# A change to a kernel

A Trainium2 kernel in Tile for eight cores. Each change is traced through the code before it is run; then its result is given, and at the end why.

## The inputs

From the reference program:

~~~python
D_MODEL = 1024
BATCH = 1
SEQ = 2048
DEPTH = 1
HEAD_DIM = 64
D_DIFF = D_MODEL // 2
D_DIL = D_MODEL - D_DIFF
DIFF_V_DIM = 2 * HEAD_DIM
N_HEADS_DIFF = D_DIFF // DIFF_V_DIM
N_HEADS_DIL = D_DIL // HEAD_DIM
D_MIX = D_DIFF + D_DIL
D_IN = 3 * D_DIFF + 3 * D_DIL
DIL_PATTERNS = ((128, 1), (512, 4), (2048, 16))
DIL_BLOCK = 64
Q_BLOCK = 128
D_FF = 4 * D_MODEL
D_PLE = 256
ROPE_THETA = 10000.0
NORM_EPS = 1e-6
SUBLN_EPS = 1e-5
NEG_INF = -1e30
kernel_name = "hybrid_diffattn_dilated_encoder_layer"
_drawn_inputs = setup_float32
def setup_float32(seed: int = 0) -> dict:
    key = jax.random.key(0)
    ks = jax.random.split(key, 20)
    f32 = jnp.float32
    nrm = lambda k, shape, s: jax.random.normal(k, shape, f32) * s
    gain = lambda k, shape: 1.0 + 0.05 * jax.random.normal(k, shape, f32)
    return {
        "x": jax.random.normal(ks[0], (BATCH, SEQ, D_MODEL), f32),
        "p": jax.random.normal(ks[1], (DEPTH, BATCH, SEQ, D_PLE), f32),
        "w_in": nrm(ks[2], (DEPTH, D_MODEL, D_IN), D_MODEL ** -0.5),
        "w_out": nrm(ks[3], (DEPTH, D_MIX, D_MODEL), D_MIX ** -0.5),
        "g_mix": gain(ks[4], (DEPTH, D_MODEL)),
        "lambda_q1": nrm(ks[5], (DEPTH, HEAD_DIM), 0.1),
        "lambda_k1": nrm(ks[6], (DEPTH, HEAD_DIM), 0.1),
        "lambda_q2": nrm(ks[7], (DEPTH, HEAD_DIM), 0.1),
        "lambda_k2": nrm(ks[8], (DEPTH, HEAD_DIM), 0.1),
        "g_subln": gain(ks[9], (DEPTH, DIFF_V_DIM)),
        "g_mlp": gain(ks[10], (DEPTH, D_MODEL)),
        "w_up": nrm(ks[11], (DEPTH, D_MODEL, D_FF), D_MODEL ** -0.5),
        "w_down": nrm(ks[12], (DEPTH, D_FF, D_MODEL), 0.5 * D_FF ** -0.5),
        "g_ple": gain(ks[13], (DEPTH, D_MODEL)),
        "w_ple_gate": nrm(ks[14], (DEPTH, D_MODEL, D_MODEL), D_MODEL ** -0.5),
        "w_ple_proj": nrm(ks[15], (DEPTH, D_PLE, D_MODEL), D_PLE ** -0.5),
        "g_final": gain(ks[16], (D_MODEL,)),
    }
def setup_float32(seed=0):
    import zlib
    import numpy as np
    out = dict(_drawn_inputs(seed))
    spreads = {}
    factors = {'lambda_q1': 8.0, 'lambda_k2': 3.149, 'g_ple': 7.338}
    for name, (base, spread) in spreads.items():
        noise = np.random.default_rng([zlib.crc32(name.encode()), seed]).standard_normal(out[name].shape)
        drawn = base * np.exp(spread * noise) if base else spread * noise
        out[name] = __import__('jax').numpy.asarray(drawn.astype(out[name].dtype))
    for name, factor in factors.items():
        out[name] = (out[name] * factor).astype(out[name].dtype)
    return out
def setup_inputs():
    return {k: jnp.asarray(v).astype(jnp.bfloat16) for k, v in setup_float32(0).items()}
~~~

## The kernel

This version passes the check below. Parts that the changes do not touch are left out, as marked.

~~~python
import math
import numpy as np
import ml_dtypes
import concourse.bass as bass
import concourse.tile as tile
from concourse import mybir
from concourse.replica_groups import get_cc_xor_peer_info
BF = mybir.dt.bfloat16
F = mybir.dt.float32
ACT = mybir.ActivationFunctionType
ALU = mybir.AluOpType
AX = mybir.AxisListType
RG = [list(range(8))]
S = 2048
D = 1024
def input_shard_spec():
    return {
        "x": (None, ("core_a", "core_b", "hbm"), None),
        "p": (None, None, ("core_a", "core_b", "hbm"), None),
    }
def _tables():
    bf = ml_dtypes.bfloat16
# ... lines 23 to 27 left out
    big = np.float32(3.3e38)
# ... lines 29 to 43 left out
def kernel(tc, ins, outs):
# ... lines 45 to 52 left out
    KB = 1024
    from contextlib import ExitStack
    with ExitStack() as st:
        ov = st.enter_context(tc.sbuf_pool(name="ov", bufs=1))
        sb = st.enter_context(tc.sbuf_pool(name="sb", bufs=1))
        wk = st.enter_context(tc.sbuf_pool(name="wk", bufs=2))
        sm = st.enter_context(tc.sbuf_pool(name="sm", bufs=4))
        pb = st.enter_context(tc.psum_pool(name="pb", bufs=4))
        po = st.enter_context(tc.psum_pool(name="po", bufs=4))
        dr = st.enter_context(tc.tile_pool(name="dr", bufs=1, space=bass.MemoryType.DRAM))
        def after(inst, prev):
            tc.add_manual_dep(
                inst.ins, prev.ins.name,
                mybir.DependencyInfo(mybir.DependencyClass.NoSync, mybir.DependencyReason.DATA), reason="order")
        loads = []
        def wload(out, in_):
            i = nc.sync.dma_start(out=out, in_=in_)
            loads.append(i)
            if len(loads) > 2:
                tc.add_manual_dep(
                    i.ins, loads[-3].ins.name,
                    mybir.DependencyInfo(mybir.DependencyClass.Sync, mybir.DependencyReason.DATA),
                    reason="bounded prefetch",
                )
            return i
        xin = sb.tile([128, 2, D], BF, name="xin")
        for c in range(2):
            nc.sync.dma_start(out=xin[:, c, :], in_=ins["x"][0, 128 * c:128 * c + 128, :])
        misc = sb.tile([128, 1280], BF, name="misc")
        nc.scalar.dma_start(out=misc[:, 0:128], in_=misc_d[:, 0:128])
        ident, m16, ma = misc[:, 0:128], misc[:, 128:256], misc[:, 256:1280]
        growa = ov.tile([8, 128], BF, name="growa", offset=121 * KB)
        grow = ov.tile([32, 128], BF, name="grow", offset=122 * KB)
        nc.vector.memset(grow[:], 0.0)
        nc.scalar.dma_start(out=growa[:], in_=ins["g_mix"][0, :].rearrange("(k p) -> k p", p=128))
        cs = ov.tile([128, 2, 256], BF, name="cs", offset=123 * KB)
# ... lines 89 to 91 left out
        for i, (n, c0) in enumerate(order):
            t = ov.tile([128, 8, 512], BF, name=f"win_{n}", offset=8 * KB * i)
# ... lines 94 to 99 left out
        lamv = ov.tile([128, 4, 64], BF, name="lamv", offset=117 * KB)
        for i, n in enumerate(["lambda_q1", "lambda_q2", "lambda_k1", "lambda_k2"]):
            nc.sync.dma_start(out=lamv[:, i, :], in_=ins[n][0, :].partition_broadcast(128))
        gfin = sb.tile([128, D], BF, name="gfin")
        nc.sync.dma_start(out=gfin[:], in_=ins["g_final"][:].partition_broadcast(128))
        prow = ov.tile([128, 2, 256], BF, name="prow", offset=116 * KB)
        nc.sync.dma_start(out=prow[:], in_=ins["p"][0, 0].rearrange("(c p) e -> p c e", c=2))
        RX, RO, R4 = 128 * KB, 136 * KB, 64 * KB
        o = RO
        def at(shape, name, dt=BF, **kw):
            nonlocal o
            t = ov.tile(shape, dt, name=name, offset=o, **kw)
            n = 2 if dt == BF else 4
            for d in shape[1:]:
                n *= d
            o += (n + 31) // 32 * 32 * kw.get("bufs", 1)
            return t
# ... lines 117 to 126 left out
        rVd = at([128, 16, 66], "rVd")
        Kd = at([66, 2560], "Kd")
        Qd = at([66, 2048], "Qd")
# ... lines 130 to 134 left out
        rK = at([66, 8, 2, 256], "rK")
        rQ = at([66, 8, 2, 2, 64], "rQ")
        rV = at([128, 8, 2, 130], "rV")
        o_pt = max(o, 116 * KB)
        assert o_pt + 12 * KB <= RX, o
        zt = ov.tile([128, 2, 64], BF, name="zt", offset=120 * KB)
        nc.vector.memset(zt[:], 0.0)
        vpad = dr.tile([2560, 64], BF, name="vpad")
# ... lines 143 to 148 left out
        w_ple = ov.tile([128, 2, D], BF, name="w_ple_s", offset=RX + 4 * KB)
        wload(w_ple[:], ins["w_ple_proj"][0].rearrange("(k p) n -> p k n", p=128))
        wtab = ov.tile([128, 3968], BF, name="wtab", offset=0)
        wload(wtab[:], win_d[:, :])
        nc.vector.memset(sV[:, :, :, 128:130], 1.0)
        def late_consts(after):
            def ms(ap, v):
                i = nc.gpsimd.memset(ap, v)
                tc.add_manual_dep(
                    i.ins, after.ins.name,
                    mybir.DependencyInfo(mybir.DependencyClass.Sync, mybir.DependencyReason.DATA), reason="norm first")
# ... lines 160 to 168 left out
        gcol = sb.tile([128, 32], F, name="gcol")
        gsub = sb.tile([128, 1], F, name="gsub")
        neglam = sb.tile([128, 1], F, name="neglam")
        def gains(src, lo, n):
            gps = po.tile([128, 32], BF, name="one")
            nc.tensor.transpose(gps[:, 0:n], src[0:n, :], ident[0:n, 0:n])
            nc.vector.tensor_copy(gcol[:, lo:lo + n], gps[:, 0:n])
        def late_gains():
            gains(grow, 8, 24)
            nc.vector.tensor_scalar(gsub[:], gcol[:, 24:25], 1.0 - (0.8 - 0.6), None, op0=ALU.mult)
            lamp = ov.tile([128, 2, 64], F, name="lamp", offset=118 * KB)
            nc.vector.tensor_tensor(lamp[:], lamv[:, 0:2, :], lamv[:, 2:4, :], op=ALU.mult)
            lams = sb.tile([128, 2], F, name="lams")
            nc.vector.tensor_reduce(lams[:], lamp[:], axis=AX.X, op=ALU.add)
            lame = sb.tile([128, 2], F, name="lame")
            nc.scalar.activation(lame[:], lams[:], ACT.Exp)
            lam_init = 0.8 - 0.6 * math.exp(0.0)
            nc.vector.scalar_tensor_tensor(neglam[:], lame[:, 1:2], -lam_init, lame[:, 0:1], op0=ALU.add, op1=ALU.subtract)
        warm = ov.tile([128, 512], BF, name="warm", offset=114 * KB + 512)
        nc.vector.memset(warm[:], 0.0)
        wps = po.tile([128, 512], F, name="one")
# ... lines 190 to 192 left out
        mhalf = sb.tile([128, 4], F, name="mhalf")
        nc.vector.memset(mhalf[:], -0.5)
        def rsqrt(out, in_, eps, n):
            t = sm.tile([128, n], F, name=f"rs_in{n}")
            nc.gpsimd.tensor_scalar(t[:], in_, eps, None, op0=ALU.add)
            nc.gpsimd.tensor_tensor(out, t[:], mhalf[:, 0:n], op=ALU.pow)
        xT = ov.tile([128, 8, 256], BF, name="xT", offset=RX)
        rx = sb.tile([128, 2], F, name="rx")
        for c in range(2):
            for n in range(2):
                tp = po.tile([128, 4, 128], BF, name="one")
# ... lines 204 to 208 left out
        ssx = sm.tile([128, 2], F, name="ssx")
        for c in range(2):
            junk = ov.tile([128, D], BF, name="junk_in", offset=124 * KB)
            nc.scalar.activation(junk[:], xin[:, c, :], ACT.Square, scale=1.0 / math.sqrt(D), accum_out=ssx[:, c:c + 1])
        rsqrt(rx[:], ssx[:], 1e-6, 2)
        rhi = sm.tile([128, 2], BF, name="rhi")
        nc.vector.tensor_copy(rhi[:], rx[:])
        rlo = sm.tile([128, 2], BF, name="rlo")
        nc.vector.tensor_tensor(rlo[:], rx[:], rhi[:], op=ALU.subtract)
        rbc = po.tile([128, 2, 128], F, name="one")
# ... lines 219 to 221 left out
        cs2 = sb.tile([128, 2, 256], BF, name="cs2")
# ... lines 223 to 226 left out
        ones2 = sb.tile([128, 2], BF, name="ones2")
# ... lines 228 to 231 left out
        def rope_block(wt):
            i = ropen[0] % 2
            ropen[0] += 1
            raw = ov.tile([128, 4, 256], BF, name=f"raw{ropen[0]}", offset=(48 + 8 * i) * KB)
            sw = ov.tile([128, 4, 256], BF, name=f"sw{ropen[0]}", offset=(50 + 8 * i) * KB)
            m1 = ov.tile([128, 4, 256], BF, name=f"m1{ropen[0]}", offset=(52 + 8 * i) * KB)
            m2 = ov.tile([128, 4, 256], BF, name=f"m2{ropen[0]}", offset=(54 + 8 * i) * KB)
            for hh in range(2):
                e = slice(2 * hh, 2 * hh + 2)
                ps = pb.tile([128, 2, 256], F, name="big")
# ... lines 242 to 245 left out
                sq = ov.tile([128, 2, 256], BF, name="sq", offset=126 * KB, bufs=2)
# ... lines 247 to 254 left out
        def a2a(dst, src, pattern):
            with tc.collective(replica_groups=RG, shared_outs=[dst], sems=1) as cc:
                (recv,) = cc.sems
                inc = cc.remote_dma_broadcast_einops(dst, src, remote_sem=recv, rearrange=pattern)
                cc.wait_inc(recv, inc, acquire=[dst])
        PAT = "R p S f -> S p R f"
# ... lines 261 to 267 left out
        def norm_cols(sq, i):
            for b in range(2):
                for c in range(2):
                    nc.tensor.matmul(nps[0][:, c, 2 * (2 * i + b):2 * (2 * i + b) + 2], sq[:, b, 128 * c:128 * c + 128], ones2[:],
                                     start=True, stop=True)
        def norm_flags():
            nm = sm.tile([128, 2], F, name="nm")
            nc.vector.tensor_reduce(nm[:], nps[0][:], axis=AX.X, op=ALU.max)
            nc.vector.tensor_tensor(nm[:], nm[:], rx[:], op=ALU.mult)
            nmb = sm.tile([128, 2], F, name="nmb")
            nc.vector.tensor_tensor(nmb[:], nm[:], rx[:], op=ALU.mult)
            nc.vector.tensor_copy(sVd[:, :, :, 64], nmb[:].unsqueeze(1).broadcast_to([128, 8, 2]))
            nc.vector.tensor_copy(sVd[:, :, :, 65], nmb[:].unsqueeze(1).broadcast_to([128, 8, 2]))
        def v_block(wt, evac):
            for c in range(2):
                ps = po.tile([128, 512], F, name="one")
                for k in range(8):
                    nc.tensor.matmul(ps[:], xT[:, k, 128 * c:128 * c + 128], wt[:, k, :], start=(k == 0), stop=(k == 7))
                evac(c, ps)
        with tc.collective(replica_groups=RG, shared_outs=[dK, dQ, dKg, dQg, dV, dVg], sems=6) as cc:
            incs = {}
            def send(i, dst, src):
                incs[i] = cc.remote_dma_broadcast_einops(dst, src, remote_sem=cc.sems[i], rearrange=PAT)
            def wait(i, dst):
                cc.wait_inc(cc.sems[i], incs[i], acquire=[dst])
            nps[0] = po.tile([128, 2, 32], F, name="one")
            m1, m2 = rope_block(win["kd"])
            sK5 = sK[:].rearrange("p (h u) m r -> p h u m r", u=2)
            for m in range(2):
                q = slice(64 * m, 64 * m + 64)
                nc.vector.tensor_tensor(sK5[:, :, 0, m, :], m1[q], m2[q], op=ALU.add)
            nc.vector.tensor_copy(sK5[:, :, 1, :, :], sK5[:, :, 0, :, :])
            send(0, dK, sK[:].rearrange("p s m r -> p s (m r)"))
            late_consts(raws[0])
            m1, m2 = rope_block(win["qd"])
            for m in range(2):
                q = slice(64 * m, 64 * m + 64)
                for c in range(2):
                    v1 = m1[q, :, 128 * c:128 * c + 128].rearrange("p h (u i) -> p h u i", u=2)
                    v2 = m2[q, :, 128 * c:128 * c + 128].rearrange("p h (u i) -> p h u i", u=2)
                    ov_ = sQ[:, :, m, c, :].rearrange("p (h u) i -> p h u i", u=2)
                    nc.vector.tensor_tensor(ov_, v1, v2, op=ALU.add)
            send(1, dQ, sQ[:].rearrange("p s m c i -> p s (m c i)"))
            for i, n, dst, rdst in ((2, "kg", sDk, dKg), (3, "qg", sDq, dQg)):
                m1, m2 = rope_block(win[n])
                d4 = dst[:].rearrange("p (b u) r -> p b u r", u=2)
                for u in range(2):
                    q = slice(64 * u, 64 * u + 64)
                    nc.vector.tensor_tensor(d4[:, :, u, :], m1[q], m2[q], op=ALU.add)
                send(i, rdst, dst[:])
            norm_flags()
            wait(0, dK)
            wait(1, dQ)
            vdl = []
            v_block(win["vg"], lambda c, ps: nc.scalar.activation(
                sVd[:, :, c, 0:64], ps[:].rearrange("p (h d) -> p h d", h=8), ACT.Copy, scale=rx[:, c:c + 1]))
            send(5, dVg, sVd[:].rearrange("p s c d -> p s (c d)"))
            v_block(win["vd"], lambda c, ps: vdl.append(nc.scalar.activation(
                sV[:, :, c, 0:128].rearrange("p (h u) d -> p h u d", u=2),
                ps[:].rearrange("p (h d) -> p h d", h=4).unsqueeze(2).broadcast_to([128, 4, 2, 128]), ACT.Copy, scale=rx[:, c:c + 1])))
            send(4, dV, sV[:].rearrange("p s c d -> p s (c d)"))
            wait(2, dKg)
            wait(3, dQg)
            wait(5, dVg)
            wait(4, dV)
        nc.gpsimd.dma_start(out=vpad[256:2304, :].rearrange("(t p) d -> p t d", p=128), in_=rVd[:, :, 0:64])
        nc.gpsimd.dma_start(out=V16[:, :, 0:64], in_=vpad[256:2304, :].rearrange("(p r) d -> p r d", r=16))
        for r in range(4):
            nc.gpsimd.dma_start(out=V4[:, :, r, 0:64], in_=vpad[:, :].rearrange("(j p r) d -> p j r d", p=128, r=4)[:, :, r, :])
        nc.gpsimd.dma_start(out=V1[:, :, 0:64], in_=vpad[192:192 + 17 * 128, :].rearrange("(j p) d -> p j d", p=128))
        late_gains()
        pT = sb.tile([128, 2, 256], BF, name="pT")
        tp = po.tile([128, 2, 256], BF, name="one")
        for c in range(2):
            for k in range(2):
                nc.tensor.transpose(tp[:, k, 128 * c:128 * c + 128], prow[:, c, 128 * k:128 * k + 128], ident)
        nc.scalar.copy(pT[:], tp[:])
        def ple_proj(c):
            ple[c] = sb.tile([128, D], BF, name=f"ple{c}")
            for n in range(2):
                ps = pb.tile([128, 512], F, name="big")
                for k in range(2):
                    nc.tensor.matmul(ps[:], pT[:, k, 128 * c:128 * c + 128], w_ple[:, k, 512 * n:512 * n + 512], start=(k == 0), stop=(k == 1))
                nc.scalar.copy(ple[c][:, 512 * n:512 * n + 512], ps[:])
        ple = [None, None]
        ple_proj(0)
        ple_proj(1)
        w_gate = sb.tile([128, 8, D], BF, name="w_gate_s")
        for hh in range(2):
            i_ = wload(w_gate[:, 4 * hh:4 * hh + 4, :], ins["w_ple_gate"][0, 512 * hh:512 * hh + 512, :].rearrange("(k p) n -> p k n", p=128))
            if hh == 0:
                tc.add_manual_dep(
                    i_.ins, vdl[-1].ins.name,
                    mybir.DependencyInfo(mybir.DependencyClass.Sync, mybir.DependencyReason.DATA), reason="exchange first")
        w_out = ov.tile([128, 8, D], BF, name="w_out_s", offset=RO)
        for hh in range(2):
            wload(w_out[:, 4 * hh:4 * hh + 4, :], ins["w_out"][0, 512 * hh:512 * hh + 512, :].rearrange("(k p) n -> p k n", p=128))
        w_up = []
        for i in range(8):
            t = ov.tile([128, 8, 512], BF, name=f"w_up{i}", offset=8 * KB * i)
            w_up.append(t)
            wload(t[:], ins["w_up"][0, :, 512 * i:512 * i + 512].rearrange("(k p) n -> p k n", p=128))
        LIM = 480.0
        fm = sm.tile([128, 1], BF, name="fm")
        nc.vector.tensor_reduce(fm[:], rVd[:, :, 64], axis=AX.X, op=ALU.max)
        fT = po.tile([1, 128], BF, name="one")
        nc.tensor.transpose(fT[:], fm[:], ident)
        f1 = sm.tile([1, 1], F, name="f1")
        nc.vector.tensor_reduce(f1[:], fT[:], axis=AX.X, op=ALU.max)
        fi = sm.tile([1, 1], mybir.dt.int32, name="fi")
        nc.vector.tensor_scalar(fi[:], f1[:], LIM, None, op0=ALU.is_gt)
        ET = mybir.EngineType
        unsafe = nc.values_load(fi[0:1, 0:1], engines=[ET.PE, ET.DVE], min_val=0, max_val=1)
        with tc.If(unsafe > 0):
            tmp = ov.tile([128, 512], F, name="wtmp", offset=o_pt + 8 * KB)
            qc = ov.tile([64, 128], BF, name="qc", offset=o_pt + 10 * KB)
            mx = ov.tile([128, 32, 4], F, name="mx", offset=o_pt + 10 * KB + 256)
            for m in range(2):
                for c in range(2):
                    for qt in range(4):
                        nc.vector.tensor_copy(qc[:].rearrange("p (s i) -> p s i", s=2), rQ[0:64, 2 * qt:2 * qt + 2, m, c, :])
                        for g in range(4):
                            ps = pb.tile([128, 512], F, name="big")
                            nc.tensor.matmul(ps[:].rearrange("p (a r) -> p a r", a=2), qc[:], rK[0:64, 2 * g:2 * g + 2, m, :], start=True, stop=True)
                            nc.vector.tensor_reduce(mx[:, 8 * m + 4 * c + qt, g:g + 1], ps[:], axis=AX.X, op=ALU.max)
            for qt in range(16):
                for g in range(4):
                    ps = pb.tile([128, 512], F, name="big")
                    nc.tensor.matmul(ps[:], Qd[0:64, 128 * qt:128 * qt + 128], Kd[0:64, 256 + 512 * g:768 + 512 * g], start=True, stop=True)
                    w0 = 1920 - 128 * qt + 512 * g
                    nc.vector.tensor_tensor(tmp[:], ps[:], wtab[:, w0:w0 + 512], op=ALU.min)
                    nc.vector.tensor_reduce(mx[:, 16 + qt, g:g + 1], tmp[:], axis=AX.X, op=ALU.max)
            m1_ = ov.tile([128, 32], F, name="m1_", offset=o_pt + 10 * KB + 768)
            nc.vector.tensor_reduce(m1_[:], mx[:], axis=AX.X, op=ALU.max)
            mhl = ov.tile([128, 2, 32], BF, name="mhl", offset=o_pt + 10 * KB + 896)
            nc.vector.tensor_scalar(mhl[:, 0, :], m1_[:], -1.0, None, op0=ALU.mult)
            nc.vector.scalar_tensor_tensor(mhl[:, 1, :], m1_[:], -1.0, mhl[:, 0, :], op0=ALU.mult, op1=ALU.subtract)
            z = ov.tile([128, 66], BF, name="z", offset=o_pt + 11 * KB)
            nc.vector.memset(z[:], 0.0)
            for i in range(32):
                nc.vector.tensor_copy(z[:, 64:66], mhl[:, :, i])
                row = po.tile([66, 128], F, name="one")
                nc.tensor.matmul(row[:], z[:], ident, start=True, stop=True)
                if i < 16:
                    m, c, qt = i // 8, i // 4 % 2, i % 4
                    nc.vector.tensor_copy(rQ[64:66, 2 * qt:2 * qt + 2, m, c, :], row[64:66, :].rearrange("p (s i) -> p s i", s=2))
                else:
                    nc.vector.tensor_copy(Qd[64:66, 128 * (i - 16):128 * (i - 16) + 128], row[64:66, :])
        rO = []
        last_so = [None]
        pending = []
        mix_in = []
        def diff_attn(c, hook=None):
            accs = [po.tile([128, 3, 129], F, name="one") for _ in range(3)]
            for a in accs:
                nc.vector.memset(a[:], 0.0)
            def acc(i):
                return accs[i // 3][:, i % 3, :]
            for t in range(16):
                if hook is not None:
                    hook(t)
                r, j = t // 2, t % 2
                pts = []
                for m in range(2):
                    sp = pb.tile([128, 512], F, name="big")
                    mm = nc.tensor.matmul(
                        sp[:].rearrange("p (s i) -> p s i", s=8),
                        rK[:, r, m, 128 * j:128 * j + 128], rQ[:, :, m, c, :], start=True, stop=True)
                    if m == 0 and pending:
                        after(mm, pending.pop(0))
                    pt = ov.tile([128, 512], BF, name="pt", offset=o_pt, bufs=8)
                    nc.scalar.activation(pt[:], sp[:], ACT.Exp, scale=0.125)
                    pts.append(pt)
                for qt in range(4):
                    for m in range(2):
                        nc.tensor.matmul(
                            acc(2 * qt + m), pts[m][:, 128 * qt:128 * qt + 128], rV[:, r, j, 0:129],
                            start=False, stop=(t == 15), skip_group_check=True)
            aS = ov.tile([128, 9, 129], F, name=f"aS{c}", offset=RX if c == 0 else 99 * KB)
            for b in range(3):
                n = 3 if b < 2 else 2
                if b == 1:
                    e_ = nc.vector.tensor_copy(aS[:, 3 * b:3 * b + n, :], accs[b][:, 0:n, :])
                else:
                    nc.scalar.copy(aS[:, 3 * b:3 * b + n, :], accs[b][:, 0:n, :])
            if mix_in:
                after(e_, mix_in[-1])
            return aS
        def diff_norm(c, aS):
            rl = sm.tile([128, 9], F, name="rl")
            nc.vector.reciprocal(rl[:, 0:8].unsqueeze(2), aS[:, 0:8, 128:129])
            rl2 = sm.tile([128, 4], F, name="rl2")
            nc.vector.tensor_scalar(rl2[:], rl[:, 0:8].rearrange("p (q m) -> p q m", m=2)[:, :, 1], neglam[:], None, op0=ALU.mult)
            od = ov.tile([128, 4, 128], F, name="od", offset=o_pt + 8 * KB)
            ss = sm.tile([128, 4], F, name="ss4")
            for qt in range(4):
                t2 = wk.tile([128, 128], F, name="t2")
                nc.vector.tensor_scalar(t2[:], aS[:, 2 * qt + 1, 0:128], rl2[:, qt:qt + 1], None, op0=ALU.mult)
                nc.vector.scalar_tensor_tensor(od[:, qt, :], aS[:, 2 * qt, 0:128], rl[:, 2 * qt:2 * qt + 1], t2[:], op0=ALU.mult, op1=ALU.add)
                junk = wk.tile([128, 128], BF, name="junk128", bufs=1)
                nc.scalar.activation(junk[:], od[:, qt, :], ACT.Square, scale=1.0 / math.sqrt(128.0), accum_out=ss[:, qt:qt + 1])
            rs = sm.tile([128, 4], F, name="rs4")
            rsqrt(rs[:], ss[:], 1e-5, 4)
            on = ov.tile([128, 4, 128], BF, name="on", offset=o_pt + 10 * KB)
            nc.vector.tensor_tensor(on[:], od[:], rs[:].unsqueeze(2).broadcast_to([128, 4, 128]), op=ALU.mult)
            tp = po.tile([128, 512], BF, name="one")
            for qt in range(4):
                nc.tensor.transpose(tp[:, 128 * qt:128 * qt + 128], on[:, qt, :], ident)
            so = ov.tile([128, 8, 64], BF, name="so", offset=o_pt + 11 * KB)
            last_so[0] = nc.vector.tensor_scalar(so[:].rearrange("p s i -> p (s i)"), tp[:], gsub[:], None, op0=ALU.mult)
            ro = sb.tile([128, 8, 64], BF, name=f"ro{c}")
            a2a(ro[:], so[:], "R p S f -> S p R f")
            rO.append(ro)
        def dil_attn(mid):
            acc = [po.tile([128, 512], F, name="one") for _ in range(4)]
            for a in acc:
                nc.vector.memset(a[:], 0.0)
            def kslice(c0, step):
                return Kd[:, c0:c0 + 127 * step + 1:step]
            def qslice(c0, step, n):
                return Qd[:, c0:c0 + (n - 1) * step + 1:step]
# ... lines 489 to 495 left out
            for rho in range(4):
                for js in ((0, 4, 1), (2, 3)):
                    g = []
                    for j in js:
                        q0 = 0 if j == 0 else 128 * (j - 1)
                        n = 128 if j in (0, 4) else 256
                        g.append((rho + 512 * j, 4, rho + 4 * q0, n, V4[:, j, rho, :]))
                    tiles.append((4, g))
            for g in [[e0, e1, mids[0]]] + [mids[i:i + 2] for i in range(1, 15, 2)]:
                tiles.append((1, [(k + off1, s, q, n, v) for (k, s, q, n, v) in g]))
            last = len(tiles) - 1
            for ti, (dil, g) in enumerate(tiles):
                if ti == 6:
                    mid()
                sp = pb.tile([128, 512], F, name="big")
                col = 0
                cols = []
                for (k0, s, q0, n, v) in g:
                    nc.tensor.matmul(sp[:, col:col + n], kslice(k0, s), qslice(q0, s, n), start=True, stop=True)
                    cols.append(col)
                    col += n
                assert col == 512
                pt_ = ov.tile([128, 512], BF, name="pt", offset=o_pt, bufs=8)
                pt = pt_[:]
                nc.scalar.activation(pt, sp[:], ACT.Exp, scale=0.125)
                if dil == 16:
                    mask = m16.unsqueeze(1).broadcast_to([128, 4, 128])
                    pv = pt.rearrange("p (a b) -> p a b", a=4)
                elif len(g) == 3:
                    mask, pv = ma[:, 0:512], pt
                else:
                    mask = ma[:, 256:512].unsqueeze(1).broadcast_to([128, 2, 256])
                    pv = pt.rearrange("p (a b) -> p a b", a=2)
                nc.vector.tensor_tensor(pv, pv, mask, op=ALU.min)
                for (k0, s, q0, n, v), c0 in zip(g, cols):
                    if dil == 16:
                        for b in range(4):
                            nc.tensor.matmul(acc[b][:, q0:q0 + 31 * 16 + 1:16], v, pt[:, c0 + 32 * b:c0 + 32 * b + 32],
                                             start=False, stop=(ti == last), skip_group_check=True)
                    elif dil == 4:
                        for a in range(n // 128):
                            b = (q0 + 4 * 128 * a) // 512
                            rho = q0 % 4
                            nc.tensor.matmul(acc[b][:, rho:rho + 127 * 4 + 1:4], v, pt[:, c0 + 128 * a:c0 + 128 * a + 128],
                                             start=False, stop=(ti == last), skip_group_check=True)
                    else:
                        if q0 // 512 == (q0 + n - 1) // 512:
                            pieces = [(0, n)]
                        else:
                            pieces = [(0, 128), (128, 128)]
                        for (a, w) in pieces:
                            b, x0 = (q0 + a) // 512, (q0 + a) % 512
                            nc.tensor.matmul(acc[b][:, x0:x0 + w], v, pt[:, c0 + a:c0 + a + w],
                                             start=False, stop=(ti == last), skip_group_check=True)
            sD = ov.tile([64, 8, 256], BF, name="sDo", offset=R4)
            dN = ov.tile([128, 2, 512], F, name="dN", offset=RX)
            dL = ov.tile([128, 2, 512], F, name="dL", offset=RX + 4 * KB)
            for b in range(4):
                q = slice(64 * (b // 2), 64 * (b // 2) + 64)
                nc.scalar.copy(dN[q, b % 2, :], acc[b][0:64, :])
                nc.vector.tensor_copy(dL[q, b % 2, :], acc[b][64:128, :])
            mixD = sb.tile([128, 4, 256], BF, name="mixD")
            def finish():
                for j in range(2):
                    rl = ov.tile([128, 512], F, name="rlD", offset=o_pt + 8 * KB)
                    nc.vector.reciprocal(rl[:], dL[:, j, :])
                    for u in range(2):
                        q = slice(64 * u, 64 * u + 64)
                        b = 2 * u + j
                        nc.vector.tensor_tensor(sD[:, 2 * b:2 * b + 2, :].rearrange("p s r -> p (s r)"), dN[q, j, :], rl[q], op=ALU.mult)
                rD = ov.tile([64, 8, 256], BF, name="rDo", offset=R4 + 4 * KB)
                a2a(rD[:], sD[:], "R p S f -> S p R f")
                r4 = rD[:].rearrange("p (j u) r -> p j u r", u=2)
                nc.vector.tensor_copy(mixD[0:64], r4[:, :, 0, :])
                mix_in.append(nc.vector.tensor_copy(mixD[64:128], r4[:, :, 1, :]))
            return mixD, finish
        h = [None, None]
        hT = [None, None]
        uT = [None, None]
        def transpose_half(hb, n, gbase, dst):
            tp = po.tile([128, 4, 128], BF, name="one")
            for k in range(4):
                mm = nc.tensor.transpose(tp[:, k, :], hb[:, 128 * k:128 * k + 128], ident)
            g = gcol[:, gbase + 4 * n:gbase + 4 * n + 4].unsqueeze(2).broadcast_to([128, 4, 128])
            nc.vector.tensor_tensor(dst[:, 4 * n:4 * n + 4, :], tp[:], g, op=ALU.mult)
            return mm
        r2 = [None, None]
        def out_half(c, n):
            if n == 0:
                h[c] = sb.tile([128, D], F, name=f"h{c}")
                hT[c] = wk.tile([128, 8, 128], BF, name="hT")
            ps = po.tile([128, 512], F, name="one")
            for k in range(8):
                lhsT = rO[c][:, 2 * k:2 * k + 2, :].rearrange("p s i -> p (s i)") if k < 4 else mixD[:, k - 4, 128 * c:128 * c + 128]
                mm = nc.tensor.matmul(ps[:], lhsT, w_out[:, k, 512 * n:512 * n + 512], start=(k == 0), stop=(k == 7))
            s_ = slice(512 * n, 512 * n + 512)
            hb = wk.tile([128, 512], BF, name="hb")
            nc.vector.tensor_tensor(hb[:], ps[:], xin[:, c, s_], op=ALU.add)
            nc.vector.tensor_tensor(h[c][:, s_], ps[:], xin[:, c, s_], op=ALU.add)
            return mm, transpose_half(hb, n, 8, hT[c])
        def sumsq(c):
            ss = sm.tile([128, 2], F, name="ss2")
            for n in range(2):
                junk = wk.tile([128, 512], BF, name="junk512", bufs=1)
                nc.scalar.activation(junk[:], h[c][:, 512 * n:512 * n + 512], ACT.Square, scale=1.0 / math.sqrt(D), accum_out=ss[:, n:n + 1])
            return ss
        def out_norm(c):
            ss = sumsq(c)
            t = sm.tile([128, 1], F, name="r2in")
            nc.vector.tensor_scalar(t[:], ss[:, 0:1], ss[:, 1:2], 1e-6, op0=ALU.add, op1=ALU.add)
            r2[c] = sb.tile([128, 1], F, name=f"r2_{c}")
            nc.vector.reciprocal(r2[c][:], t[:])
        def up(c, mid=None, at=4):
            uT[c] = ov.tile([128, 32, 128], BF, name=f"uT{c}", offset=RX if c == 0 else RO)
            for f in range(8):
                if f == at and mid is not None:
                    mid()
                ps = po.tile([128, 4, 128], F, name="one")
                for b in range(4):
                    for k in range(8):
                        nc.tensor.matmul(ps[:, b, :], w_up[f][:, k, 128 * b:128 * b + 128], hT[c][:, k, :], start=(k == 0), stop=(k == 7))
                rl = wk.tile([128, 4, 128], BF, name="relu")
                nc.scalar.activation(rl[:], ps[:], ACT.Relu)
                nc.vector.tensor_tensor(uT[c][:, 4 * f:4 * f + 4, :], rl[:], rl[:], op=ALU.mult)
        DN = list(range(8, 16)) + list(range(0, 8)) + list(range(16, 32))
        hT2 = [None, None]
        gps_ = [None, None]
        rg = [None, None]
        def rstd_row(c):
            ss = sumsq(c)
            t = sm.tile([128, 1], F, name="rgin")
            nc.gpsimd.tensor_scalar(t[:], ss[:, 0:1], ss[:, 1:2], 1e-6, op0=ALU.add, op1=ALU.add)
            r = sm.tile([128, 1], F, name="rg")
            nc.gpsimd.tensor_tensor(r[:], t[:], mhalf[:, 0:1], op=ALU.pow)
            return r
        def down(c):
            hT2[c] = wk.tile([128, 8, 128], BF, name="hT")
            for n in range(2):
                ps = pb.tile([128, 512], F, name="big")[:]
                for k in DN:
                    nc.tensor.matmul(ps, uT[c][:, k, :], w_dn[k // 4][:, k % 4, 512 * n:512 * n + 512], start=(k == DN[0]), stop=(k == DN[-1]))
                s_ = slice(512 * n, 512 * n + 512)
                hb = wk.tile([128, 512], BF, name="hb")
                nc.vector.scalar_tensor_tensor(hb[:], ps, r2[c][:], h[c][:, s_], op0=ALU.mult, op1=ALU.add)
                if n == 0:
                    transpose_half(hb, n, 16, hT2[c])
                nc.vector.scalar_tensor_tensor(h[c][:, s_], ps, r2[c][:], h[c][:, s_], op0=ALU.mult, op1=ALU.add)
            rg[c] = rstd_row(c)
            return lambda: transpose_half(hb, 1, 16, hT2[c])
        def gate_mm(c, kk):
            if kk == 0:
                gps_[c] = [po.tile([128, 512], F, name="one") for n in range(2)]
            if True:
                for n in range(2):
                    for k in range(4 * kk, 4 * kk + 4):
                        nc.tensor.matmul(gps_[c][n][:], hT2[c][:, k, :], w_gate[:, k, 512 * n:512 * n + 512],
                                         start=(k == 0), stop=(k == 7))
        def gate_post(c, cc):
            sg = ov.tile([128, D], BF, name=f"sg{c}", offset=RO + (12 + 2 * c) * KB)
            for n in range(2):
                s_ = slice(512 * n, 512 * n + 512)
                nc.scalar.activation(sg[:, s_], gps_[c][n][:], ACT.Sigmoid, scale=rg[c][:])
                nc.vector.tensor_tensor(sg[:, s_], sg[:, s_], ple[c][:, s_], op=ALU.mult)
                nc.vector.tensor_tensor(h[c][:, s_], h[c][:, s_], sg[:, s_], op=ALU.add)
            r = rstd_row(c)
            ob = ov.tile([128, D], BF, name=f"ob{c}", offset=RO + (8 + 2 * c) * KB)
            for n in range(2):
                s_ = slice(512 * n, 512 * n + 512)
                nc.vector.scalar_tensor_tensor(ob[:, s_], h[c][:, s_], r[:], gfin[:, s_], op0=ALU.mult, op1=ALU.mult)
            for arm in tc.SwitchCoreId([mybir.EngineType.Pool]):
                me = arm.logical % 8
                base = arm.logical - me
                if me:
                    to = get_cc_xor_peer_info(arm.logical, me, node_id_4=arm.node_id_4)
                    near = me < 4
                    ga = gas[c][0 if near else 1]
                    cc.remote_dma(ga[:, me - 1 if near else me - 4, :], ob[:], remote_sem=cc.sems[2 * c + (not near)],
                                  pid=to.peer_pid, routing_id=to.peer_routing_id, dma_engine_mask=to.peer_dma_mask)
                else:
                    if c == 0:
                        cc.wait_entry_barrier(synchronizes=[g[:] for gg in gas for g in gg])
                    for i, rs_ in enumerate((range(1, 4), range(4, 8))):
                        n = sum(bin(get_cc_xor_peer_info(base + r_, r_, node_id_4=arm.node_id_4).peer_dma_mask).count("1")
                                for r_ in rs_)
                        cc.wait_inc(cc.sems[2 * c + i], n, acquire=[gas[c][i][:]])
            with tc.If(pid_sp == 0):
                o4 = outs[0][0].rearrange("(r c p) d -> p r c d", r=8, c=2)
                nc.sync.dma_start(out=o4[:, 0, c, :], in_=ob[:])
                nc.sync.dma_start(out=o4[:, 1:4, c, :], in_=gas[c][0][:])
                nc.sync.dma_start(out=o4[:, 4:8, c, :], in_=gas[c][1][:])
        aS0 = diff_attn(0)
        mixD, dil_finish = dil_attn(lambda: diff_norm(0, aS0))
        w_dn = [None] * 8
        def load_dn(i):
            t = ov.tile([128, 4, D], BF, name=f"w_dn{i}", offset=(64 + 8 * i) * KB)
            w_dn[i] = t
            return wload(t[:], ins["w_down"][0, 512 * i:512 * i + 512, :].rearrange("(k p) n -> p k n", p=128))
        for i in (2, 3):
            load_dn(i)
        def hook(t):
            if t == 1:
                dil_finish()
                load_dn(1)
                load_dn(0)
            if t == 11:
                mm0, tr0 = out_half(0, 0)
                mm1, tr1 = out_half(0, 1)
                out_norm(0)
                pending.extend([mm0, mm1, tr0, tr1])
        aS1 = diff_attn(1, hook=hook)
        up(0, lambda: diff_norm(1, aS1))
        for i in (4, 5, 6, 7):
            d = load_dn(i)
            tc.add_manual_dep(
                d.ins, last_so[0].ins.name,
                mybir.DependencyInfo(mybir.DependencyClass.Sync, mybir.DependencyReason.DATA), reason="exchange first")
        out_half(1, 0)
        out_half(1, 1)
        out_norm(1)
        fin = down(0)
        up(1, fin, at=1)
        gas = [[ov.tile([128, 3 + i, D], BF, name=f"ga{c}{i}", offset=(16 * c + 6 * i) * KB) for i in range(2)] for c in range(2)]
# ... lines 718 to 727 left out
~~~

## The check

Each version is built for the chip and then run in the instruction-level simulator with its race detector on. The run must end, and the outputs must be finite and agree with the reference within bounds. A version can fail by a data race, a semaphore race, a deadlock, NaN or inf, wrong values, a read of memory that it has not written, or a refusal by the build. The simulator fills memory that was never written with NaN and refuses most reads of bytes that still belong to an earlier tile. Tile gives a tile its slot at its first write; tiles of one tag take their slots in the order in which the code first writes them, while other ready work may be reordered; a deadlock over slots is found when the kernel is built.

## Change 1, to the kernel above

~~~diff
--- before.py
+++ after.py
@@ -330,7 +330,7 @@
             wait(3, dQg)
             wait(5, dVg)
             wait(4, dV)
-        nc.gpsimd.dma_start(out=vpad[256:2304, :].rearrange("(t p) d -> p t d", p=128), in_=rVd[:, :, 0:64])
+        vst = nc.gpsimd.dma_start(out=vpad[256:2304, :].rearrange("(t p) d -> p t d", p=128), in_=rVd[:, :, 0:64])
         nc.gpsimd.dma_start(out=V16[:, :, 0:64], in_=vpad[256:2304, :].rearrange("(p r) d -> p r d", r=16))
         for r in range(4):
             nc.gpsimd.dma_start(out=V4[:, :, r, 0:64], in_=vpad[:, :].rearrange("(j p r) d -> p j r d", p=128, r=4)[:, :, r, :])
@@ -342,63 +342,48 @@
             for k in range(2):
                 nc.tensor.transpose(tp[:, k, 128 * c:128 * c + 128], prow[:, c, 128 * k:128 * k + 128], ident)
         nc.scalar.copy(pT[:], tp[:])
-        def ple_proj(c):
+        def ple_proj(c, prev=None):
             ple[c] = sb.tile([128, D], BF, name=f"ple{c}")
             for n in range(2):
                 ps = pb.tile([128, 512], F, name="big")
                 for k in range(2):
-                    nc.tensor.matmul(ps[:], pT[:, k, 128 * c:128 * c + 128], w_ple[:, k, 512 * n:512 * n + 512], start=(k == 0), stop=(k == 1))
+                    mm = nc.tensor.matmul(ps[:], pT[:, k, 128 * c:128 * c + 128], w_ple[:, k, 512 * n:512 * n + 512], start=(k == 0), stop=(k == 1))
+                    if prev is not None and n == 0 and k == 0:
+                        after(mm, prev)
                 nc.scalar.copy(ple[c][:, 512 * n:512 * n + 512], ps[:])
         ple = [None, None]
         ple_proj(0)
-        ple_proj(1)
-        w_gate = sb.tile([128, 8, D], BF, name="w_gate_s")
-        for hh in range(2):
-            i_ = wload(w_gate[:, 4 * hh:4 * hh + 4, :], ins["w_ple_gate"][0, 512 * hh:512 * hh + 512, :].rearrange("(k p) n -> p k n", p=128))
-            if hh == 0:
-                tc.add_manual_dep(
-                    i_.ins, vdl[-1].ins.name,
-                    mybir.DependencyInfo(mybir.DependencyClass.Sync, mybir.DependencyReason.DATA), reason="exchange first")
-        w_out = ov.tile([128, 8, D], BF, name="w_out_s", offset=RO)
-        for hh in range(2):
-            wload(w_out[:, 4 * hh:4 * hh + 4, :], ins["w_out"][0, 512 * hh:512 * hh + 512, :].rearrange("(k p) n -> p k n", p=128))
-        w_up = []
-        for i in range(8):
-            t = ov.tile([128, 8, 512], BF, name=f"w_up{i}", offset=8 * KB * i)
-            w_up.append(t)
-            wload(t[:], ins["w_up"][0, :, 512 * i:512 * i + 512].rearrange("(k p) n -> p k n", p=128))
-        LIM = 480.0
+        LIM = 0.0
         fm = sm.tile([128, 1], BF, name="fm")
         nc.vector.tensor_reduce(fm[:], rVd[:, :, 64], axis=AX.X, op=ALU.max)
         fT = po.tile([1, 128], BF, name="one")
-        nc.tensor.transpose(fT[:], fm[:], ident)
+        fT_mm = nc.tensor.transpose(fT[:], fm[:], ident)
         f1 = sm.tile([1, 1], F, name="f1")
         nc.vector.tensor_reduce(f1[:], fT[:], axis=AX.X, op=ALU.max)
         fi = sm.tile([1, 1], mybir.dt.int32, name="fi")
         nc.vector.tensor_scalar(fi[:], f1[:], LIM, None, op0=ALU.is_gt)
+        ple_proj(1, fT_mm)
         ET = mybir.EngineType
-        unsafe = nc.values_load(fi[0:1, 0:1], engines=[ET.PE, ET.DVE], min_val=0, max_val=1)
+        unsafe = nc.values_load(fi[0:1, 0:1], engines=[ET.PE, ET.DVE, ET.Activation], min_val=0, max_val=1)
         with tc.If(unsafe > 0):
-            tmp = ov.tile([128, 512], F, name="wtmp", offset=o_pt + 8 * KB)
+            tmp = ov.tile([128, 4, 512], F, name="wtmp", offset=8 * KB)
             qc = ov.tile([64, 128], BF, name="qc", offset=o_pt + 10 * KB)
-            mx = ov.tile([128, 32, 4], F, name="mx", offset=o_pt + 10 * KB + 256)
-            for m in range(2):
-                for c in range(2):
-                    for qt in range(4):
-                        nc.vector.tensor_copy(qc[:].rearrange("p (s i) -> p s i", s=2), rQ[0:64, 2 * qt:2 * qt + 2, m, c, :])
-                        for g in range(4):
-                            ps = pb.tile([128, 512], F, name="big")
-                            nc.tensor.matmul(ps[:].rearrange("p (a r) -> p a r", a=2), qc[:], rK[0:64, 2 * g:2 * g + 2, m, :], start=True, stop=True)
-                            nc.vector.tensor_reduce(mx[:, 8 * m + 4 * c + qt, g:g + 1], ps[:], axis=AX.X, op=ALU.max)
+            m1_ = ov.tile([128, 32], F, name="m1_", offset=o_pt + 10 * KB + 768)
+            for i in range(16):
+                m, c, qt = i // 8, i // 4 % 2, i % 4
+                nc.scalar.copy(qc[:].rearrange("p (s i) -> p s i", s=2), rQ[0:64, 2 * qt:2 * qt + 2, m, c, :])
+                for g in range(4):
+                    ps = pb.tile([128, 512], F, name="big")
+                    nc.tensor.matmul(ps[:].rearrange("p (a r) -> p a r", a=2), qc[:], rK[0:64, 2 * g:2 * g + 2, m, :], start=True, stop=True)
+                    nc.scalar.copy(tmp[:, g, :], ps[:])
+                nc.vector.tensor_reduce(m1_[:, i:i + 1], tmp[:].rearrange("p a b -> p (a b)"), axis=AX.X, op=ALU.max)
             for qt in range(16):
                 for g in range(4):
                     ps = pb.tile([128, 512], F, name="big")
                     nc.tensor.matmul(ps[:], Qd[0:64, 128 * qt:128 * qt + 128], Kd[0:64, 256 + 512 * g:768 + 512 * g], start=True, stop=True)
                     w0 = 1920 - 128 * qt + 512 * g
-                    nc.vector.tensor_tensor(tmp[:], ps[:], wtab[:, w0:w0 + 512], op=ALU.min)
-                    nc.vector.tensor_reduce(mx[:, 16 + qt, g:g + 1], tmp[:], axis=AX.X, op=ALU.max)
-            m1_ = ov.tile([128, 32], F, name="m1_", offset=o_pt + 10 * KB + 768)
-            nc.vector.tensor_reduce(m1_[:], mx[:], axis=AX.X, op=ALU.max)
+                    nc.vector.tensor_tensor(tmp[:, g, :], ps[:], wtab[:, w0:w0 + 512], op=ALU.min)
+                nc.vector.tensor_reduce(m1_[:, 16 + qt:17 + qt], tmp[:].rearrange("p a b -> p (a b)"), axis=AX.X, op=ALU.max)
             mhl = ov.tile([128, 2, 32], BF, name="mhl", offset=o_pt + 10 * KB + 896)
             nc.vector.tensor_scalar(mhl[:, 0, :], m1_[:], -1.0, None, op0=ALU.mult)
             nc.vector.scalar_tensor_tensor(mhl[:, 1, :], m1_[:], -1.0, mhl[:, 0, :], op0=ALU.mult, op1=ALU.subtract)
@@ -410,9 +395,24 @@
                 nc.tensor.matmul(row[:], z[:], ident, start=True, stop=True)
                 if i < 16:
                     m, c, qt = i // 8, i // 4 % 2, i % 4
-                    nc.vector.tensor_copy(rQ[64:66, 2 * qt:2 * qt + 2, m, c, :], row[64:66, :].rearrange("p (s i) -> p s i", s=2))
+                    nc.scalar.copy(rQ[64:66, 2 * qt:2 * qt + 2, m, c, :], row[64:66, :].rearrange("p (s i) -> p s i", s=2))
                 else:
-                    nc.vector.tensor_copy(Qd[64:66, 128 * (i - 16):128 * (i - 16) + 128], row[64:66, :])
+                    nc.scalar.copy(Qd[64:66, 128 * (i - 16):128 * (i - 16) + 128], row[64:66, :])
+        w_out = ov.tile([128, 8, D], BF, name="w_out_s", offset=RO)
+        for hh in range(2):
+            i_ = wload(w_out[:, 4 * hh:4 * hh + 4, :], ins["w_out"][0, 512 * hh:512 * hh + 512, :].rearrange("(k p) n -> p k n", p=128))
+            if hh == 0:
+                tc.add_manual_dep(
+                    i_.ins, vst.ins.name,
+                    mybir.DependencyInfo(mybir.DependencyClass.Sync, mybir.DependencyReason.DATA), reason="exchange first")
+        w_up = []
+        for i in range(8):
+            t = ov.tile([128, 8, 512], BF, name=f"w_up{i}", offset=8 * KB * i)
+            w_up.append(t)
+            wload(t[:], ins["w_up"][0, :, 512 * i:512 * i + 512].rearrange("(k p) n -> p k n", p=128))
+        w_gate = sb.tile([128, 8, D], BF, name="w_gate_s")
+        for hh in range(2):
+            wload(w_gate[:, 4 * hh:4 * hh + 4, :], ins["w_ple_gate"][0, 512 * hh:512 * hh + 512, :].rearrange("(k p) n -> p k n", p=128))
         rO = []
         last_so = [None]
         pending = []
@@ -552,7 +552,7 @@
             dL = ov.tile([128, 2, 512], F, name="dL", offset=RX + 4 * KB)
             for b in range(4):
                 q = slice(64 * (b // 2), 64 * (b // 2) + 64)
-                nc.scalar.copy(dN[q, b % 2, :], acc[b][0:64, :])
+                (nc.scalar.copy if b % 2 else nc.vector.tensor_copy)(dN[q, b % 2, :], acc[b][0:64, :])
                 nc.vector.tensor_copy(dL[q, b % 2, :], acc[b][64:128, :])
             mixD = sb.tile([128, 4, 256], BF, name="mixD")
             def finish():
@@ -642,26 +642,35 @@
                 nc.vector.scalar_tensor_tensor(h[c][:, s_], ps, r2[c][:], h[c][:, s_], op0=ALU.mult, op1=ALU.add)
             rg[c] = rstd_row(c)
             return lambda: transpose_half(hb, 1, 16, hT2[c])
+        GP = [(0, 512), (512, 768), (768, 1024)]
         def gate_mm(c, kk):
             if kk == 0:
-                gps_[c] = [po.tile([128, 512], F, name="one") for n in range(2)]
-            if True:
-                for n in range(2):
-                    for k in range(4 * kk, 4 * kk + 4):
-                        nc.tensor.matmul(gps_[c][n][:], hT2[c][:, k, :], w_gate[:, k, 512 * n:512 * n + 512],
-                                         start=(k == 0), stop=(k == 7))
+                gps_[c] = [po.tile([128, b_ - a_], F, name="one") for a_, b_ in GP]
+            for (a_, b_), ps in zip(GP, gps_[c]):
+                for k in range(4 * kk, 4 * kk + 4):
+                    nc.tensor.matmul(ps[:], hT2[c][:, k, :], w_gate[:, k, a_:b_], start=(k == 0), stop=(k == 7))
         def gate_post(c, cc):
             sg = ov.tile([128, D], BF, name=f"sg{c}", offset=RO + (12 + 2 * c) * KB)
+            hg = ov.tile([128, D], F, name=f"hg{c}", offset=32 * KB + 4 * c * KB)
+            ss = sm.tile([128, 3], F, name="ss3")
+            for i, (a_, b_) in enumerate(GP):
+                s_ = slice(a_, b_)
+                nc.scalar.activation(sg[:, s_], gps_[c][i][:], ACT.Sigmoid, scale=rg[c][:])
+                nc.vector.tensor_tensor(sg[:, s_], sg[:, s_], ple[c][:, s_], op=ALU.mult)
+                nc.vector.tensor_tensor(h[c][:, s_], h[c][:, s_], sg[:, s_], op=ALU.add)
+                junk = wk.tile([128, 512], BF, name="junk512", bufs=1)
+                nc.scalar.activation(junk[:, 0:b_ - a_], h[c][:, s_], ACT.Square, scale=1.0 / math.sqrt(D), accum_out=ss[:, i:i + 1])
+            t = sm.tile([128, 1], F, name="rgin")
+            nc.gpsimd.tensor_tensor(t[:], ss[:, 0:1], ss[:, 1:2], op=ALU.add)
+            nc.gpsimd.tensor_scalar(t[:], t[:], ss[:, 2:3], 1e-6, op0=ALU.add, op1=ALU.add)
+            r = sm.tile([128, 1], F, name="rg")
+            nc.gpsimd.tensor_tensor(r[:], t[:], mhalf[:, 0:1], op=ALU.pow)
             for n in range(2):
                 s_ = slice(512 * n, 512 * n + 512)
-                nc.scalar.activation(sg[:, s_], gps_[c][n][:], ACT.Sigmoid, scale=rg[c][:])
-                nc.vector.tensor_tensor(sg[:, s_], sg[:, s_], ple[c][:, s_], op=ALU.mult)
-                nc.vector.tensor_tensor(h[c][:, s_], h[c][:, s_], sg[:, s_], op=ALU.add)
-            r = rstd_row(c)
+                nc.vector.tensor_tensor(hg[:, s_], h[c][:, s_], gfin[:, s_], op=ALU.mult)
             ob = ov.tile([128, D], BF, name=f"ob{c}", offset=RO + (8 + 2 * c) * KB)
-            for n in range(2):
-                s_ = slice(512 * n, 512 * n + 512)
-                nc.vector.scalar_tensor_tensor(ob[:, s_], h[c][:, s_], r[:], gfin[:, s_], op0=ALU.mult, op1=ALU.mult)
+            nc.vector.tensor_scalar(ob[:, 0:512], hg[:, 0:512], r[:], None, op0=ALU.mult)
+            nc.scalar.activation(ob[:, 512:1024], hg[:, 512:1024], ACT.Copy, scale=r[:])
             for arm in tc.SwitchCoreId([mybir.EngineType.Pool]):
                 me = arm.logical % 8
                 base = arm.logical - me
~~~

### Trace

1. The diff, hunk by hunk.
 - `vst` names the store of `rVd` into `vpad`.
 - `ple_proj` gains `prev`, a NoSync edge on its first matmul. `ple_proj(1, fT_mm)` moves below the `fi` computation (pb tag "big").
 - The `w_gate`, `w_out` and `w_up` loads move below the If, in the order `w_out`, `w_up`, `w_gate`. The first waits on `vst` instead of `vdl[-1]`.
 - `LIM` goes from 480.0 to 0.0, and `values_load` adds Activation.
 - The If body is rewritten: `tmp` becomes `[128, 4, 512]` F at 8 KB, `mx` goes, and several copies move to ScalarE.
 - `dN` copies alternate between engines.
 - `gate_mm` uses three "one" tiles instead of two. `gate_post` gains `hg` at 32 KB + 4c KB, tag `ss3`, and a split write of `ob`.

2. `LIM = 0.0`: does the branch now run? `rVd[:, :, 64]` carries `nmb`, a maximum of column sums of `sq` (presumably squares; the rest of `rope_block` is left out) scaled twice by `rx`. It is positive, so `is_gt` gives 1, inside `max_val=1`. The body runs on every core and must be right by itself, so it gets a full trace.

3. Engines in the body: PE matmuls, `nc.scalar.copy`, and `nc.vector` operations. The list is `[ET.PE, ET.DVE, ET.Activation]`, so each engine that must branch holds the value. No gpsimd or sync instruction remains inside. The set is complete.

4. Bytes of the body's tiles.
 - `tmp` is 4·512·4 = 8192 bytes, at 8–16 KB.
 - `wtab` is 3968·2 = 7936 bytes at 0, so it ends below 8192.
 - `qc` is o_pt+10 KB to +256, `m1_` is +768 to +896, `mhl` is +896 to +1024, and `z` is at +11 KB. These do not overlap.
 - Who else holds 8–16 KB? The second `win_` tile does earlier. Its readers are matmuls of the exchange, before the If in the code, so the slot's release orders them ahead of `tmp`'s first write.
 - `w_up1` (8–16 KB) and `w_up0` (0–8 KB) are now written below the If, so they wait for the readers of `tmp` and `wtab`. With the load left above the If, the new `tmp` would have collided with a live weight; the move removes that case.

5. First loop.
 - i=0 gives m=0, c=0, qt=0: `qc` takes `rQ[0:64, 0:2, 0, 0, :]`, shape 64×2×64, matching `qc` as 64×2×64. Four matmuls of N=512 fill four "big" tiles, ACT copies each into `tmp[:, g, :]`, and one reduce over 2048 elements writes `m1_[:, 0:1]`.
 - i=7 gives m=0, c=1, qt=3, column 7; i=15 gives m=1, c=1, qt=3, column 15.
 - The old index was 8m+4c+qt, the same number.
 - Can ACT overwrite `tmp[:, 0, :]` for i=1 while VectorE still reduces i=0? Both access one tile, so the overlap is tracked and a wait is generated. The same holds for `qc` against PE.

6. Second loop. For qt=0, g=3: w0 = 1920+1536 = 3456, ending at 3968, the table's width. For qt=15, g=0: w0 = 0. For qt=7, g=1: w0 = 1536. `tensor_tensor` has one PSUM input, `ps`, which is legal. Columns 16 to 31 of `m1_` are written, so all 32 exist before `mhl` reads them, and no element of `tmp` is read unwritten.

7. Write-back. `row[64:66, :]` is two partitions of PSUM starting at 64, read by ScalarE into `rQ[64:66, ...]` (2×2×64) or `Qd[64:66, ...]` (2×128). The SBUF destination may be bf16; the 4-byte rule concerns PSUM writes. Column i is decoded with the same m, c, qt as in step 5.
 The hi/lo pair is added to scores through rows 64:66 of `rK` and `Kd`. Their constants are probably set in lines left out; those rows are untouched here, and the 66-row matmuls read them already. Subtracting a row maximum cancels between numerator and denominator in both attentions, and each denominator keeps a term near 1, so no zero divisor follows from these lines.

8. `ple_proj(1, fT_mm)`. `after(mm, prev)` resolves to the outer function, since `late_consts(after)` shadows it only inside itself. `fT` needs `rVd`, `fm` and one "one" slot; none of those needs `ple[1]`. No cycle. `ple[1]` is next read in `gate_post(1)`.

9. Sync queue. `w_out` half 0 waits on `vst`, a Pool-issued DMA after the collective waits; nothing in that chain waits on a load after `wtab`. `w_up0` and `w_up1` then wait on the If, and the sync loads that the If needs, `wtab` among them, are issued earlier on the same queue. `w_gate`, behind `w_up7`, is first needed in `gate_mm`. `loads[-3]` always points to an earlier load. The lost edge on `vdl[-1]` concerned `w_gate`, an own sb tile whose bytes no send reads; `w_out` at RO still waits for release of whatever RO tiles it overlaps. This closes.

10. `dN`. b=0 and b=2 are VectorE reads of `acc[b][0:64]`; for b=2 they land on partitions 64:128, an output shift as `dL` makes in the other direction. b=1 has ACT on partitions 0–63 and VectorE on 64–127 of one bank: different quadrants, which the Trainium skill's PSUM page says may be accessed together, and Tile's same-bank tracking serialises them in any case.

11. `gate_mm` slots: 512, 256 and 256 columns, each tile its own bank, so no `start` flag clears another group's bits. Could three of four "one" slots starve a transpose? `down(1)` and its `fin` need one "one" slot each in turn, and 3+1 = 4. A second set of three must wait for `gps_[0]`, released by sigmoids that need `rg[0]` and `gps_[0]`, not the second set. The call order is in lines left out, so a hold across calls cannot be fully excluded, but no printed line forms a cycle.

12. `gate_post`.
 - `hg` is 4 KB at 32–36 and 36–40 KB; the `gas` tiles end at 14 and 30 KB. The earlier owner is `w_up4`, last read in `up(1)`, before `gate_post` in the code as far as the printed calls show.
 - `ss3` columns 0, 1 and 2 are each written by `accum_out` before Pool adds them; 1e-6 enters once.
 - "rg" is taken four times in all, as before, with four bufs, so `rg[c]` survives.
 - Growth is 4·32 = 128 bytes for `ss3`.
 - `ob` halves 0:512 and 512:1024 are covered by VectorE and ACT; `scale=r[:]` with Copy is a per-partition operand, which the skill's ScalarE page allows. The remote DMA reads `ob[:]`, so it depends on both writers.

13. Weighing. No fault followed from any step. The riskiest new access is `tmp` at 8 KB inside a branch that now always runs; it closes on `w_up` being loaded below the If and on `wtab` ending at 7936. What remains is the unseen tail of `gate_mm` calls and the unseen constant rows. The forecast is a pass.

Verdict before the run: it passes the check (chance of passing: 80 in 100).

### Result

The version passed the check.

## Why change 1 passed

A near version deadlocked:

~~~text
concourse.bass_interp.DeadlockException: Deadlock detected!
Tile wtmp_678 (needed by I-677, BassTileConditionalBlock from kernel.py::383) is waiting for a slot of tag 'offset=8192 bytes=8192 bufs=1 align_bytes=32' of pool 'ov' (bufs=1); all of that tag's slots are held by w_up1_648.
Tile w_up0_646 (needed by I-647, InstDMACopy from kernel.py::69) is waiting for a slot of tag 'offset=0 bytes=8192 bufs=1 align_bytes=32' of pool 'ov' (bufs=1); live tiles on the bytes of that tag's free slots: wtab_180.
[cut]
~~~

From that version to this one:

~~~diff
--- before.py
+++ after.py
@@ -364,19 +364,4 @@
         nc.vector.tensor_scalar(fi[:], f1[:], LIM, None, op0=ALU.is_gt)
         ple_proj(1, fT_mm)
-        w_out = ov.tile([128, 8, D], BF, name="w_out_s", offset=RO)
-        for hh in range(2):
-            i_ = wload(w_out[:, 4 * hh:4 * hh + 4, :], ins["w_out"][0, 512 * hh:512 * hh + 512, :].rearrange("(k p) n -> p k n", p=128))
-            if hh == 0:
-                tc.add_manual_dep(
-                    i_.ins, vst.ins.name,
-                    mybir.DependencyInfo(mybir.DependencyClass.Sync, mybir.DependencyReason.DATA), reason="exchange first")
-        w_up = []
-        for i in range(8):
-            t = ov.tile([128, 8, 512], BF, name=f"w_up{i}", offset=8 * KB * i)
-            w_up.append(t)
-            wload(t[:], ins["w_up"][0, :, 512 * i:512 * i + 512].rearrange("(k p) n -> p k n", p=128))
-        w_gate = sb.tile([128, 8, D], BF, name="w_gate_s")
-        for hh in range(2):
-            wload(w_gate[:, 4 * hh:4 * hh + 4, :], ins["w_ple_gate"][0, 512 * hh:512 * hh + 512, :].rearrange("(k p) n -> p k n", p=128))
         ET = mybir.EngineType
         unsafe = nc.values_load(fi[0:1, 0:1], engines=[ET.PE, ET.DVE, ET.Activation], min_val=0, max_val=1)
@@ -414,4 +399,19 @@
                 else:
                     nc.scalar.copy(Qd[64:66, 128 * (i - 16):128 * (i - 16) + 128], row[64:66, :])
+        w_out = ov.tile([128, 8, D], BF, name="w_out_s", offset=RO)
+        for hh in range(2):
+            i_ = wload(w_out[:, 4 * hh:4 * hh + 4, :], ins["w_out"][0, 512 * hh:512 * hh + 512, :].rearrange("(k p) n -> p k n", p=128))
+            if hh == 0:
+                tc.add_manual_dep(
+                    i_.ins, vst.ins.name,
+                    mybir.DependencyInfo(mybir.DependencyClass.Sync, mybir.DependencyReason.DATA), reason="exchange first")
+        w_up = []
+        for i in range(8):
+            t = ov.tile([128, 8, 512], BF, name=f"w_up{i}", offset=8 * KB * i)
+            w_up.append(t)
+            wload(t[:], ins["w_up"][0, :, 512 * i:512 * i + 512].rearrange("(k p) n -> p k n", p=128))
+        w_gate = sb.tile([128, 8, D], BF, name="w_gate_s")
+        for hh in range(2):
+            wload(w_gate[:, 4 * hh:4 * hh + 4, :], ins["w_ple_gate"][0, 512 * hh:512 * hh + 512, :].rearrange("(k p) n -> p k n", p=128))
         rO = []
         last_so = [None]
~~~

The easiest place to break was `wtmp`, now `[128, 4, 512]` F: 4·512·4 = 8192 bytes at offset 8 KB, exactly where `w_up1` goes. What keeps it right is that the `w_up` loop is written below `with tc.If(unsafe > 0):`. Tiles of one tag are first written in code order (the stated check), and the message shows `ov` tagging by offset and size. So `wtmp` takes the slot first, the branch ends, and `w_up1` follows.

The near version has the loop above the If. `w_up1_648` takes the tag, and `wtmp_678`, needed by the conditional block I-677, waits for it. Its release needs the reads in `up(0)`, which come after attention; attention reads the rows of `rQ` and `Qd` that the branch writes. A second link closes the same loop: `w_up0_646` waits for `wtab_180`, which the branch reads, and `up(0)` multiplies with `w_up[0]` before `w_up[1]`.

In the kernel before change 1 the loads also stood above the If, but `tmp` lay at `o_pt + 8 * KB`, outside the `w_up` bytes, so of the `w_up` tiles only `w_up0` needed bytes that the branch uses (those of `wtab`); no tile of the branch waited for a weight. The build stops the near version, so no program reaches a chip.

The trace in hindsight. The forecast was right. Step 4 decided it: it put `tmp` on 8–16 KB, ended `wtab` at 7936, and named the near fault in advance ("With the load left above the If"). Step 9 added that the later loads wait on the branch without a cycle. Recounted: the byte ranges, `w0` of 3456, 0 and 1536, column 8m+4c+qt, the `gas` ends of 14 and 30 KB, and four takes of "rg". Step 7 guesses at where the constant rows are set, and its "term near 1" for the dilated heads rests on `_tables`; step 11 left the `gate_mm` call order open, step 12 the last `gate_post` calls. The pass settles these doubts in the simulator; a chip run is not run.

To carry over. When a scratch tile inside a conditional is moved to a fixed offset that a later weight tile also uses, check that the weight's first write stands after the conditional in the code. If it stands before, the slots deadlock whenever the weight's release depends on what the conditional produces, as it does here through attention.
